# Overlapping the end of the expert score pass with the start of the value pass, and sharing the final output sums among three engines

A Trainium2 kernel in raw Bass, reviewed for correctness before it was run.

## The reference

~~~python
import jax, jax.numpy as jnp
from jax import lax
import numpy as np
D_MODEL = 1024
BATCH = 1
SEQ = 256
DEPTH = 1
DEC_BATCH = 8
DEC_SEQ = 4
PAST_LEN = 256
PAGE_SIZE = 128
N_HEADS = 8
HEAD_DIM = D_MODEL // N_HEADS
N_KV_HEADS = 2
GROUP = N_HEADS // N_KV_HEADS
N_IDX_HEADS = 8
IDX_DIM = 64
TOPK_MAX = 256
Q_BLOCK = 128
D_CONV = D_MODEL
CONV_WIDTH = 31
N_SUBKEYS = 128
N_EXPERTS = N_SUBKEYS * N_SUBKEYS
PEER_HEADS = 8
PEER_KEY_DIM = 256
PEER_HALF = PEER_KEY_DIM // 2
PEER_TOPK = 16
PEER_CHUNK = 256
N_ADA = 6
EPS = 1e-6
NEG_INF = -1e30
SPLITS = (N_HEADS * HEAD_DIM, N_KV_HEADS * HEAD_DIM, N_KV_HEADS * HEAD_DIM,
          N_IDX_HEADS * IDX_DIM, IDX_DIM, N_IDX_HEADS, 2 * D_CONV, 2 * D_MODEL)
D_IN = sum(SPLITS)
F32 = jnp.float32
kernel_name = 'dsa_conformer_peer_adaln_decode_step'
def rms_norm(x, g):
    xf = x.astype(F32)
    y = xf * lax.rsqrt(jnp.mean(xf * xf, axis=-1, keepdims=True) + EPS)
    return (y * g.astype(F32)).astype(x.dtype)
def layer_norm(x, g, b):
    xf = x.astype(F32)
    xc = xf - jnp.mean(xf, axis=-1, keepdims=True)
    y = xc * lax.rsqrt(jnp.mean(xc * xc, axis=-1, keepdims=True) + EPS)
    return (y * g.astype(F32) + b.astype(F32)).astype(x.dtype)
def alibi_slopes():
    return jnp.exp2(-8.0 * jnp.arange(1, N_HEADS + 1, dtype=F32) / N_HEADS)
def ada_mod(c, w_ada, b_ada):
    m = jax.nn.silu(c) @ w_ada + b_ada
    return jnp.split(m[:, None, :], N_ADA, axis=-1)
def take_rows(a, idx):
    return jax.vmap(lambda ab, ib: ab[ib])(a, idx)
def sparse_attn_block(q, qi, wi, q_pos, ki_all, topk, gather_kv, slopes):
    n, tq = q.shape[:2]
    L = ki_all.shape[1]
    s = jnp.einsum('nthd,nsd->nths', qi.astype(F32), ki_all.astype(F32)) * (IDX_DIM ** -0.5)
    iscore = jnp.einsum('nths,nth->nts', jax.nn.relu(s), wi.astype(F32)) * (N_IDX_HEADS ** -0.5)
    causal = jnp.arange(L, dtype=jnp.int32)[None, :] <= q_pos[:, None]
    iscore = jnp.where(causal[None], iscore, NEG_INF)
    _, idx = lax.top_k(iscore, topk)
    valid = idx <= q_pos[None, :, None]
    k_sel, v_sel = gather_kv(idx)
    qg = q.reshape(n, tq, N_KV_HEADS, GROUP, HEAD_DIM).astype(F32)
    logits = jnp.einsum('ntvgd,ntjvd->ntvgj', qg, k_sel.astype(F32)) * (HEAD_DIM ** -0.5)
    dist = (q_pos[None, :, None] - idx).astype(F32)
    logits = logits - slopes.reshape(N_KV_HEADS, GROUP)[None, None, :, :, None] * dist[:, :, None, None, :]
    logits = jnp.where(valid[:, :, None, None, :], logits, NEG_INF)
    p = jax.nn.softmax(logits, axis=-1)
    out = jnp.einsum('ntvgj,ntjvd->ntvgd', p, v_sel.astype(F32))
    return out.reshape(n, tq, N_HEADS * HEAD_DIM).astype(q.dtype)
def prompt_attention(q, k, v, qi, ki, wi):
    b, s = q.shape[:2]
    nblk = s // Q_BLOCK
    topk = min(TOPK_MAX, s // 4)
    slopes = alibi_slopes()
    def gather_kv(idx):
        return take_rows(k, idx), take_rows(v, idx)
    def blocks(a):
        return jnp.swapaxes(a.reshape((b, nblk, Q_BLOCK) + a.shape[2:]), 0, 1)
    pos = jnp.arange(s, dtype=jnp.int32).reshape(nblk, Q_BLOCK)
    out = lax.map(lambda a: sparse_attn_block(a[0], a[1], a[2], a[3], ki, topk, gather_kv, slopes),
                  (blocks(q), blocks(qi), blocks(wi), pos))
    return jnp.swapaxes(out, 0, 1).reshape(b, s, N_HEADS * HEAD_DIM)
def sample_attention(q, k, v, qi, ki, wi, cache_k, cache_v, cache_idx_k, page_table):
    bd, t = q.shape[:2]
    page = cache_k.shape[1]
    past = page_table.shape[1] * page
    ki_past = cache_idx_k[page_table].reshape(bd, past, IDX_DIM)
    ki_all = jnp.concatenate([ki_past, ki.astype(ki_past.dtype)], axis=1)
    topk = min(TOPK_MAX, (past + t) // 4)
    def gather_kv(idx):
        in_past = (idx < past)[..., None, None]
        pidx = jnp.minimum(idx, past - 1)
        phys = jnp.take_along_axis(page_table, (pidx // page).reshape(bd, -1), axis=1).reshape(idx.shape)
        off = pidx % page
        nidx = jnp.clip(idx - past, 0, t - 1)
        return (jnp.where(in_past, cache_k[phys, off], take_rows(k, nidx)),
                jnp.where(in_past, cache_v[phys, off], take_rows(v, nidx)))
    q_pos = past + jnp.arange(t, dtype=jnp.int32)
    return sparse_attn_block(q, qi, wi, q_pos, ki_all, topk, gather_kv, alibi_slopes())
def conv_branch(u, left, w_dw, b_dw, ln_g, ln_b, w_conv_out):
    a, g = jnp.split(u, 2, axis=-1)
    z = a * jax.nn.sigmoid(g)
    zp = jnp.concatenate([left.astype(z.dtype), z], axis=1)
    y = lax.conv_general_dilated(zp, w_dw[:, None, :].astype(z.dtype), (1,), 'VALID',
                                 dimension_numbers=('NWC', 'WIO', 'NWC'),
                                 feature_group_count=D_CONV) + b_dw
    y = jax.nn.silu(layer_norm(y, ln_g, ln_b))
    return y @ w_conv_out, zp[:, zp.shape[1] - (CONV_WIDTH - 1):]
def peer(h, w_q_peer, sub_keys1, sub_keys2, u_emb, v_emb):
    shape = h.shape
    flat = h.reshape(-1, shape[-1])
    m = flat.shape[0]
    nch = -(-m // PEER_CHUNK)
    flat = jnp.pad(flat, ((0, nch * PEER_CHUNK - m), (0, 0))).reshape(nch, PEER_CHUNK, shape[-1])
    n_cand = PEER_TOPK * PEER_TOPK
    def chunk(xc):
        qh = (xc @ w_q_peer).astype(F32).reshape(PEER_CHUNK, PEER_HEADS, 2, PEER_HALF)
        s1 = jnp.einsum('chd,kd->chk', qh[:, :, 0], sub_keys1.astype(F32))
        s2 = jnp.einsum('chd,kd->chk', qh[:, :, 1], sub_keys2.astype(F32))
        v1, i1 = lax.top_k(s1, PEER_TOPK)
        v2, i2 = lax.top_k(s2, PEER_TOPK)
        cand_s = (v1[..., :, None] + v2[..., None, :]).reshape(PEER_CHUNK, PEER_HEADS, n_cand)
        cand_id = (i1[..., :, None] * N_SUBKEYS + i2[..., None, :]).reshape(PEER_CHUNK, PEER_HEADS, n_cand)
        top_s, top_j = lax.top_k(cand_s, PEER_TOPK)
        eid = jnp.take_along_axis(cand_id, top_j, axis=-1)
        gate = jax.nn.softmax(top_s, axis=-1)
        act = jax.nn.gelu(jnp.einsum('chkd,cd->chk', u_emb[eid], xc).astype(F32))
        return jnp.einsum('chk,chkd->cd', (gate * act).astype(v_emb.dtype), v_emb[eid])
    out = lax.map(chunk, flat).reshape(-1, shape[-1])[:m]
    return out.reshape(shape).astype(h.dtype)
def trunk_layer(x, c, attn_fn, conv_left, p):
    shift1, scale1, gate1, shift2, scale2, gate2 = ada_mod(c, p['w_ada'], p['b_ada'])
    n, t, _ = x.shape
    h = rms_norm(x, p['g_norm1']) * (1 + scale1) + shift1
    points = np.cumsum(SPLITS)[:-1].tolist()
    q, k, v, qi, ki, wi, u_conv, gates = jnp.split(h @ p['w_in'], points, axis=-1)
    q = rms_norm(q.reshape(n, t, N_HEADS, HEAD_DIM), p['g_q'])
    k = rms_norm(k.reshape(n, t, N_KV_HEADS, HEAD_DIM), p['g_k'])
    v = v.reshape(n, t, N_KV_HEADS, HEAD_DIM)
    qi = qi.reshape(n, t, N_IDX_HEADS, IDX_DIM)
    attn = attn_fn(q, k, v, qi, ki, wi)
    conv_out, conv_state = conv_branch(u_conv, conv_left, p['w_dw'], p['b_dw'],
                                       p['ln_g'], p['ln_b'], p['w_conv_out'])
    g_attn, g_conv = jnp.split(jax.nn.sigmoid(gates), 2, axis=-1)
    merged = g_attn * (attn @ p['w_o_attn']) + g_conv * conv_out
    x = x + gate1 * (merged @ p['w_out'])
    h2 = rms_norm(x, p['g_norm2']) * (1 + scale2) + shift2
    x = x + gate2 * peer(h2, p['w_q_peer'], p['sub_keys1'], p['sub_keys2'], p['u_emb'], p['v_emb'])
    return x, k, v, ki, conv_state
def setup_inputs(seed: int = 0) -> dict:
    key = jax.random.key(seed)
    ks = jax.random.split(key, 32)
    n_pages = PAST_LEN // PAGE_SIZE
    n_used = DEC_BATCH * n_pages
    n_pool = n_used + (n_used + 3) // 4
    def nrm(k, shape, s=1.0):
        return s * jax.random.normal(k, shape, F32)
    page_table = jax.random.permutation(ks[6], n_pool)[:n_used].reshape(DEC_BATCH, n_pages).astype(jnp.int32)
    return {
        'x_prompt': nrm(ks[0], (BATCH, SEQ, D_MODEL)),
        'x_sample': nrm(ks[1], (DEC_BATCH, DEC_SEQ, D_MODEL)),
        'cache_k': nrm(ks[2], (n_pool, PAGE_SIZE, N_KV_HEADS, HEAD_DIM)),
        'cache_v': nrm(ks[3], (n_pool, PAGE_SIZE, N_KV_HEADS, HEAD_DIM)),
        'cache_idx_k': nrm(ks[4], (n_pool, PAGE_SIZE, IDX_DIM)),
        'state_conv': nrm(ks[5], (DEC_BATCH, CONV_WIDTH - 1, D_CONV), 0.5),
        'page_table': page_table,
        'c_prompt': nrm(ks[7], (BATCH, D_MODEL)),
        'c_sample': nrm(ks[8], (DEC_BATCH, D_MODEL)),
        'w_ada': nrm(ks[9], (D_MODEL, N_ADA * D_MODEL), 0.5 * D_MODEL ** -0.5),
        'b_ada': nrm(ks[10], (N_ADA * D_MODEL,), 0.01),
        'g_norm1': 1.0 + nrm(ks[11], (D_MODEL,), 0.01),
        'g_norm2': 1.0 + nrm(ks[12], (D_MODEL,), 0.01),
        'w_in': nrm(ks[13], (D_MODEL, D_IN), D_MODEL ** -0.5),
        'g_q': 1.0 + nrm(ks[14], (HEAD_DIM,), 0.01),
        'g_k': 1.0 + nrm(ks[15], (HEAD_DIM,), 0.01),
        'w_o_attn': nrm(ks[16], (N_HEADS * HEAD_DIM, D_MODEL), (N_HEADS * HEAD_DIM) ** -0.5),
        'w_dw': nrm(ks[17], (CONV_WIDTH, D_CONV), CONV_WIDTH ** -0.5),
        'b_dw': nrm(ks[18], (D_CONV,), 0.01),
        'ln_g': 1.0 + nrm(ks[19], (D_CONV,), 0.01),
        'ln_b': nrm(ks[20], (D_CONV,), 0.01),
        'w_conv_out': nrm(ks[21], (D_CONV, D_MODEL), D_CONV ** -0.5),
        'w_out': nrm(ks[22], (D_MODEL, D_MODEL), D_MODEL ** -0.5),
        'w_q_peer': nrm(ks[23], (D_MODEL, PEER_HEADS * PEER_KEY_DIM), D_MODEL ** -0.5),
        'sub_keys1': nrm(ks[24], (N_SUBKEYS, PEER_HALF), PEER_HALF ** -0.5),
        'sub_keys2': nrm(ks[25], (N_SUBKEYS, PEER_HALF), PEER_HALF ** -0.5),
        'u_emb': nrm(ks[26], (N_EXPERTS, D_MODEL), D_MODEL ** -0.5),
        'v_emb': nrm(ks[27], (N_EXPERTS, D_MODEL), 0.25),
    }
def reference(x_prompt, x_sample, cache_k, cache_v, cache_idx_k, state_conv, page_table, c_prompt, c_sample,
              w_ada, b_ada, g_norm1, g_norm2, w_in, g_q, g_k, w_o_attn, w_dw, b_dw, ln_g, ln_b,
              w_conv_out, w_out, w_q_peer, sub_keys1, sub_keys2, u_emb, v_emb):
    p = {'w_ada': w_ada, 'b_ada': b_ada, 'g_norm1': g_norm1, 'g_norm2': g_norm2, 'w_in': w_in,
         'g_q': g_q, 'g_k': g_k, 'w_o_attn': w_o_attn, 'w_dw': w_dw, 'b_dw': b_dw, 'ln_g': ln_g,
         'ln_b': ln_b, 'w_conv_out': w_conv_out, 'w_out': w_out, 'w_q_peer': w_q_peer,
         'sub_keys1': sub_keys1, 'sub_keys2': sub_keys2, 'u_emb': u_emb, 'v_emb': v_emb}
    def sample_attn(q, k, v, qi, ki, wi):
        return sample_attention(q, k, v, qi, ki, wi, cache_k, cache_v, cache_idx_k, page_table)
    y_prompt, y_sample = x_prompt, x_sample
    for _ in range(DEPTH):
        prompt_left = jnp.zeros((x_prompt.shape[0], CONV_WIDTH - 1, D_CONV), x_prompt.dtype)
        y_prompt, k_p, v_p, ki_p, conv_p = trunk_layer(y_prompt, c_prompt, prompt_attention, prompt_left, p)
        y_sample, k_s, v_s, ki_s, conv_s = trunk_layer(y_sample, c_sample, sample_attn, state_conv, p)
    return (y_prompt, y_sample, k_p, v_p, ki_p, conv_p, k_s, v_s, ki_s, conv_s)
_drawn_inputs = setup_inputs
def setup_inputs(seed=0):
    import zlib
    import numpy as np
    out = dict(_drawn_inputs(seed))
    spreads = {}
    factors = {'b_ada': 3.874,
     'g_norm1': 3.939,
     'g_norm2': 22.595,
     'g_q': 8.0,
     'g_k': 5.618,
     'b_dw': 8.0,
     'ln_g': 31.136,
     'ln_b': 31.692}
    for name, (base, spread) in spreads.items():
        noise = np.random.default_rng([zlib.crc32(name.encode()), seed]).standard_normal(out[name].shape)
        drawn = base * np.exp(spread * noise) if base else spread * noise
        out[name] = __import__('jax').numpy.asarray(drawn.astype(out[name].dtype))
    for name, factor in factors.items():
        out[name] = (out[name] * factor).astype(out[name].dtype)
    return out
~~~

## The kernel before

This version passed the check below.

Parts that the change does not touch are left out, as marked.

~~~python
from contextlib import ExitStack
import numpy as np
import concourse.bass as bass
from concourse import mybir
P = 128
D = 1024
KC = D // P
TP, NSEQ, TD = 256, 8, 4
TS = NSEQ * TD
T = TP + TS
NQ = TP // P
NT = NQ + 1
NG = 1 + NSEQ
H, KV = 8, 2
HG = H // KV
IH, ID = 8, 64
CW = 31
LEFT = CW - 1
PAGE, NPAGES = 128, 2
PAST = PAGE * NPAGES
PROMPT_TOPK = TP // 4
SAMPLE_TOPK = (PAST + TD) // 4
NSUB, PH, PTOP = 128, 8, 16
EPS = 1e-6
NEG = -1e30
TAKEN = -3e38
R = 4
ADA_COLS = 512
NGRP = 6 * D // ADA_COLS
NFIRST = 2 * D // ADA_COLS
CG = ADA_COLS // P
QK_SCALE = P ** -0.5
IDX_SCALE = ID ** -0.5
HEAD_SCALE = IH ** -0.5
VW = KV * P + IH
CONV = [(kind, k) for k in range(KC) for kind in ("conv_a", "conv_g")]
LINEAR = (CONV[:12] + [("ki", 0)] + [("qi", n) for n in range(4)] + CONV[12:]
# ... lines 38 to 42 left out
TILE, NLIN = {}, NFIRST * R
# ... lines 44 to 46 left out
NTILES = NLIN + 2 * NSUB
FIRST = [2, 0, 3, 1]
CW_ADA = 32
# ... lines 50 to 61 left out
HEAD = LINEAR[:LINEAR.index(("gate_a", 0))]
# ... lines 63 to 65 left out
HEAD = spread(HEAD, 0, 16, 2)
GATE_A = spread([("gate_a", n) for n in range(KC)], 16, 8)
GATE_B = [("gate_b", n) for n in range(KC)]
MERGE = []
for n in range(KC):
    MERGE += [("ada", NGRP - 2 + n // R, n % R), ("conv_out", n)]
    if n == 0:
        MERGE.append(("turn", NGRP - 3))
    if n == 4:
        MERGE.append(("turn", NGRP - 2))
REST = [("turn", NGRP - 1)] + [(kind, n) for kind, m in (("attn_out", KC), ("out", KC), ("peer_q", 2 * PH))
                               for n in range(m)]
PLAN = HEAD + GATE_A + GATE_B + MERGE + REST
def at_of(key):
    return TILE[key[:2]] + key[2] if key[0] == "ada" else TILE[key]
POS = {("ada", g, s): i * R + s for i, g in enumerate(FIRST) for s in range(R)}
LOADS = [g * R + s for g in FIRST for s in range(R)]
for key in PLAN:
    if key[0] not in ("v", "turn"):
        POS[key] = len(LOADS)
        LOADS.append(at_of(key))
assert len(LOADS) == NLIN and sorted(LOADS) == list(range(NLIN))
MIXED = TP // 4
BEFORE = 44
SOFTMAX = 20
TURN = BEFORE - R
AFTER = NSUB - MIXED - BEFORE
assert BEFORE % R == 0 and MIXED % R == 0 and AFTER % R == 0 and NSUB % R == 0
NWIDE = 8
assert NWIDE % R == 0 and NWIDE + R <= NFIRST * R
def loaded(pos):
    return 16 * ((pos - NWIDE) // R + 1)
def slot_of(c):
    return (NLIN + c) % R
def loads_before(c):
    return (NLIN + c - NWIDE) // R
BANKED = [key for key in PLAN if key[0] not in ("conv_a", "ada")]
NBANK = 2
BANK = {key: n % NBANK for n, key in enumerate(BANKED)}
ACT_EVAC, n_evac = {}, 0
for key in BANKED:
    if key[0] in ("ki", "qi", "v", "gate_a", "gate_b", "turn", "peer_q"):
        n_evac += 1
        ACT_EVAC[key] = n_evac
# ... lines 110 to 112 left out
STAGES = [("gate_a", "gate_b"), ("conv_out",), ("attn_out",), ("out",), ("peer_q",)]
CUT = [key for key in PLAN if any(key[0] in kinds for kinds in STAGES)]
QK = [("k", n) for n in range(KV)] + [("q", n) for n in range(H)]
QK_AT = 3
def tokens(t):
    return (slice(t * P, t * P + P), P) if t < NQ else (slice(TP, T), TS)
def build(nc, a):
    f32, f32r, bf16 = mybir.dt.float32, mybir.dt.float32r, mybir.dt.bfloat16
    i32, u32 = mybir.dt.int32, mybir.dt.uint32
    ALU, ACT, AX = mybir.AluOpType, mybir.ActivationFunctionType, mybir.AxisListType
    with ExitStack() as ctx:
        def sb(name, *shape, dt=f32):
            return ctx.enter_context(nc.sbuf_tensor(name, [P] + list(shape), dt))
        def sem(name):
            return ctx.enter_context(nc.semaphore(name))
# ... lines 128 to 131 left out
        NBIG = NSUB * T
        big = sb("big", NBIG)
        with ExitStack() as before_gates:
            def sb_early(name, *shape, dt=f32):
                return before_gates.enter_context(nc.sbuf_tensor(name, [P] + list(shape), dt))
# ... lines 137 to 259 left out
        tail.at = NSUB * TP
        rows_a = tail.take(2, D)
        rows = [rows_a[:, 0], rows_a[:, 1], big[:, 18 * TP:18 * TP + D]]
        NROW = len(rows)
        s_pick = rows_a[:, 0, 0:3 * PH * PTOP].rearrange("p (w k) -> p w k", w=3).bitcast(u32)
        s_sum = tail.take(D)
        act_odd = tail.take(R, TP)
        NHOT = 4
        parts = sb("parts", 4, TP)
        act = sb("act", 2, T)
        gate2 = sb("gate2", KC, NG)
        hot1 = sb("hot1", NHOT, 2, P, dt=f32r)
        hot2 = sb("hot2", NHOT, P, dt=f32r)
        act_bs = [parts[:, :, :], act_odd]
        pick_at = sb("pick_at", 3, TS, dt=u32)
        pick_gate = pick_at[:, 2].bitcast(f32)
        pick_act = sb("pick_act", TS)
        fold = sb("fold", TS)
        wr = rhs_parts[:, :, :].rearrange("p a n -> p (a n)")[:, 0:4 * TP].rearrange("p (s a t) -> p s a t", a=2, t=TP)
        end = Region(big, NBIG)
        xe = end.take(KC, T)
        ye = end.take(KC, T)
        assert end.at <= 18 * TP
        dtmp = s_sum[:, 0:KC * TS]
        act_dram = nc.dram_tensor("act_dram", [P, NSUB, TP], f32, kind="Internal").ap()
        s_act_dram = nc.dram_tensor("s_act_dram", [NSUB * P * TS, 1], f32, kind="Internal").ap()
        s_act_rows = s_act_dram.rearrange("(c p t) o -> c p (t o)", p=P, t=TS)
        x_dram = nc.dram_tensor("x_dram", [P, KC, T], f32, kind="Internal").ap()
        ps = [ctx.enter_context(nc.psum_tensor(f"ps{b}", [P, 512], f32)) for b in range(8)]
        lin, adab, stb, pa = ps[0:NBANK], ps[2], ps[3], ps[4:8]
        iota_ps = ps[7][:, 0:P]
        tile_loaded = [sem(f"tile_loaded{s}") for s in range(R)]
        wide_loaded = [sem(f"wide_loaded{n}") for n in range(NWIDE)]
        tile_done = sem("tile_done")
        v_done = sem("v_done")
        u_done = sem("u_done")
        bank_done = sem("bank_done")
        o_done = sem("o_done")
        hi_ready = sem("hi_ready")
        lo_ready = sem("lo_ready")
        hi_used = sem("hi_used")
        act_stored = [sem(f"act_stored{s}") for s in range(2)]
        act_loaded = [sem(f"act_loaded{s}") for s in range(2)]
        s_picked = sem("s_picked")
        s_picks_in = sem("s_picks_in")
        s_weighted = sem("s_weighted")
        row_in = [sem(f"row_in{s}") for s in range(NROW)]
        row_zero = sem("row_zero")
        row_summed = sem("row_summed")
        s_folded = sem("s_folded")
        y_half = sem("y_half")
        s_scaled = sem("s_scaled")
        x_stored = sem("x_stored")
        x_loaded = sem("x_loaded")
        rhs_hi = sem("rhs_hi")
        rhs_lo = sem("rhs_lo")
        s_rhs_hi = sem("s_rhs_hi")
        s_rhs_lo = sem("s_rhs_lo")
        lin_hi = sem("lin_hi")
        lin_hi_used = sem("lin_hi_used")
        lin_lo = sem("lin_lo")
        hot_used = sem("hot_used")
        w_hi = sem("w_hi")
        w_lo = sem("w_lo")
        conv_stored = sem("conv_stored")
        mask_in = sem("mask_in")
        c_in = sem("c_in")
        inputs = sem("inputs")
        state_in = sem("state_in")
        conv_staged = sem("conv_staged")
# ... lines 330 to 418 left out
        def _(sp):
# ... lines 420 to 444 left out
            def u_turn(g):
                for n in range(R):
                    load_expert(g * R + n, n)
                    sp.wait_ge(gelued, g * R + (n + 1))
                    sp.dma_start(act_dram[:, bass.ds(g * R + n, 1), :].rearrange("p o t -> p (o t)"), act[:, n % 2, 0:TP])\
                        .then_inc(act_stored[n % 2], 16)
                    sp.dma_start(s_act_rows[bass.ds(g * R + n, 1)].rearrange("o p t -> (o p) t"), act[:, n % 2, TP:T])\
                        .then_inc(act_stored[n % 2], 16)
            with sp.Fori(0, NSUB // R - 2) as g:
                u_turn(g)
            sp.wait_ge(gate_copied, 2 * MIXED)
            for s in range(2):
                sp.wait_ge(act_stored[s], 32 * (NSUB // 2 - R))
            for b in range(2):
                sp.dma_start(act_bs[b], act_dram[:, b * R:(b + 1) * R, :]).then_inc(act_loaded[b], 16)
            sp.wait_ge(s_picked, 2)
            for q4 in range(4):
                sp.dma_start(pick_at[q4 * TS:(q4 + 1) * TS], s_pick[0:TS, :, q4 * TS:(q4 + 1) * TS])\
                    .then_inc(s_picks_in, 16)
            with sp.Fori(NSUB // R - 2, NSUB // R) as g:
                u_turn(g)
            for s in range(2):
                sp.wait_ge(act_stored[s], 32 * NSUB // 2)
            def v_turn(g, b):
                sp.wait_ge(w_lo, g * R)
                sp.dma_start(act_bs[b], act_dram[:, bass.ds(g * R + R, R), :]).then_inc(act_loaded[b], 16)
                for n in range(R):
                    load_expert(g * R + (NSUB + n), n)
            for n in range(R):
                load_expert(NSUB + n, n)
            with sp.Fori(0, 5) as g2:
                v_turn(g2 * 2 + 1, 0)
                v_turn(g2 * 2 + 2, 1)
            sp.dma_start(xe, x_dram).then_inc(x_loaded, 16)
            with sp.Fori(5, NSUB // (2 * R) - 1) as g2:
                v_turn(g2 * 2 + 1, 0)
                v_turn(g2 * 2 + 2, 1)
            sp.wait_ge(s_scaled, 2)
            for half in range(2):
                ks = slice(half * KC // 2, (half + 1) * KC // 2)
                sp.wait_ge(y_out, ks.stop)
                sp.dma_start(a["yT"][:, ks], ye[:, ks]).then_inc(stored, 16)
            sp.wait_ge(stored, 16 * 6)
        @block.gpsimd
        def _(pool):
            pool.dma_start(pages[0:1, :], a["pages"]).then_inc(pages_in, 16)
            nc.gpsimd.memset(cs, 0.0).then_inc(zeroed, 1)
            nc.gpsimd.memset(ones[:, :], 1.0).then_inc(zeroed, 1)
            nc.gpsimd.memset(eps, EPS).then_inc(zeroed, 1)
            nc.gpsimd.memset(zp[:, :, 0:LEFT], 0.0).then_inc(zeroed, 1)
            nc.gpsimd.memset(pick_head, 0.0).then_inc(zeroed, 1)
            pool.wait_ge(zeroed, 5)
            nc.gpsimd.memset(pick_head[:, len(QK) - 1:len(QK)], 1.0).then_inc(zeroed, 1)
            pool.wait_ge(mod_turned, 2)
            pool.dma_start(v_w, a["v_w"]).then_inc(vw_in, 16)
            for dst, src in ((dist_w, "dist"), (causal_w, "causal")):
                pool.dma_start(dst, a[src]).then_inc(mask_in, 16)
            pool.wait_ge(rhs_hi, KC)
            nc.gpsimd.tensor_tensor(rhs_parts[:, 1], hT[:, :, :].rearrange("p k t -> p (k t)"),
                                    rhs_parts[:, 0].bitcast(f32), ALU.subtract).then_inc(rhs_lo, KC)
            pool.wait_ge(conv_staged, 2)
# ... lines 506 to 518 left out
            pool.wait_ge(conv_stored, 32)
            nc.gpsimd.memset(s_q, 0.0).then_inc(s_q_zero, 1)
            for dst, src in ((alibi_past, "alibi_past"), (alibi_new[0:TS], "alibi_new"), (own[0:TS], "own")):
                pool.dma_start(dst, a[src]).then_inc(attn_in, 16)
# ... lines 523 to 542 left out
            for n in range(R):
                cut_low(n, n, u_done, n - 1 if n >= 2 else None)
            with pool.Fori(1, NSUB // R) as g:
                for n in range(R):
                    cut_low(g * R + n, n, u_done, g * R + (n - 1))
            value_rows = a["stream"].rearrange("c p n -> (c p) n")
            def gather_row(j):
# ... lines 550 to 552 left out
            def gather_score(j):
                pool.indirect_dma_start(pick_act[:, j:j + 1], None, s_act_dram,
                                        bass.IndirectOffsetOnAxis(ap=pick_at[:, 1, j:j + 1], axis=0))\
                    .then_inc(row_in[j % NROW], 16)
            pool.wait_ge(gate_copied, 2 * MIXED)
            nc.gpsimd.memset(s_sum, 0.0).then_inc(row_zero, 1)
            pool.wait_ge(s_picks_in, 64)
            for j in range(2):
                gather_row(j)
            for s in range(2):
                pool.wait_ge(act_stored[s], 32 * NSUB // 2)
            for j in range(TS):
                if j == 2:
                    pool.wait_ge(weighted, 18 + D // TP)
                if j >= NROW:
                    pool.wait_ge(row_summed, j - NROW + 1)
                if j >= 2:
                    gather_row(j)
                gather_score(j)
        @block.scalar
        def _(eng):
            def square_all(src, *ready):
                eng.wait_ge(*ready)
                nc.scalar.activation(xn[:, :, :], src[:, :, :], ACT.Square).then_inc(squares, 1)
            def root(value):
                eng.wait_ge(stats, value)
                nc.scalar.activation(rstd, stb[:, 0:T], ACT.Sqrt, bias=eps, scale=1.0 / D).then_inc(stat_r, 1)
            eng.dma_start(cT, a["cT"]).then_inc(c_in, 16)
            eng.dma_start(x[:, :, :], a["xT"]).then_inc(inputs, 16)
            for dst, src in ((ident[:, :], "ident"), (iota_f, "iota"), (gnorm[:, :, :], "gnorm"), (badaT, "badaT")):
                eng.dma_start(dst, a[src]).then_inc(consts, 16)
            eng.wait_ge(c_in, 16)
            eng.wait_ge(zeroed, 1)
            nc.scalar.activation(cs[:, :, 0:NG], cT, ACT.Sigmoid).then_inc(c_sig, 1)
            square_all(x, inputs, 16)
            eng.wait_ge(zeroed, 6)
            root(1)
            for dst, src in ((staged_s, "stateT"), (wdw, "wdw"), (cvec, "cvec"), (qkg, "qkg")):
                eng.dma_start(dst, a[src]).then_inc(conv_in, 16)
            for i in range(NFIRST):
                eng.wait_ge(tile_done, (i + 1) * R)
                nc.scalar.activation(m_row[:, i], lin[i % 2][:, 0:P], ACT.Copy).then_inc(ada_copied, 1)
            def group_copy(g):
                eng.wait_ge(tile_done, POS["ada", g, R - 1] + 1)
                if g >= NFIRST + 2:
                    eng.wait_ge(group_turned, g - NFIRST - 1)
                nc.scalar.activation(m_row2[:, g % 2], adab[:, 0:P], ACT.Copy).then_inc(ada_copied, 1)
            def turned_copy(g):
                key = ("turn", g)
                eng.wait_ge(group_turned, g - NFIRST + 1)
                nc.scalar.activation(mod[:, g // 2, g % 2 * CG:(g % 2 + 1) * CG],
                                     lin[BANK[key]][:, 0:P].rearrange("p (c g) -> p c g", g=CW_ADA)[:, :, 0:NG],
                                     ACT.Copy).then_inc(act_evac, 1)
            def evac(key, dst, func=ACT.Copy):
                eng.wait_ge(tile_done, POS[key] + 1)
                nc.scalar.activation(dst, lin[BANK[key]][:, 0:T], func).then_inc(act_evac, 1)
            def cut_tile(key):
                n, at = CUT.index(key), POS[key]
                eng.wait_ge(tile_loaded[at % R], loaded(at))
                if n >= 2:
                    eng.wait_ge(lin_hi_used, n - 1)
                    eng.wait_ge(lin_lo, n - 1)
                nc.scalar.activation(split[:, n % 2, 0], ring[:, at % R, :], ACT.Copy).then_inc(lin_hi, 1)
            def cut_rhs(src, ready, each):
                for k in range(KC):
                    if k == 0 or each:
                        eng.wait_ge(ready, max(1, each * (k + 1)))
                    nc.scalar.activation(rhs_parts[:, 0, k * T:(k + 1) * T], src[:, k], ACT.Copy).then_inc(rhs_hi, 1)
            cut_rhs(hT, h_ready, 3)
            eng.wait_ge(conv_in, 64)
            nc.scalar.activation(zs[:, :, :, 0:LEFT], staged_s, ACT.Copy).then_inc(state_in, 1)
            def load_page(n):
                page = eng.value_load(pages[0:1, n:n + 1], min_val=0, max_val=a["cache_k"].shape[0] - 1)
# ... lines 626 to 628 left out
            for key in HEAD:
# ... lines 630 to 652 left out
                else:
# ... lines 654 to 658 left out
                    if key == ("q", 3):
                        eng.wait_ge(z_ready, 2 * KC)
                        nc.scalar.activation(staged_s, zs[:, :, :, TD:TD + LEFT], ACT.Copy).then_inc(conv_staged, 1)
                        nc.scalar.activation(staged_p, zp[:, :, TP:TP + LEFT], ACT.Copy).then_inc(conv_staged, 1)
            cut_tile(("gate_a", 1))
            eng.wait_ge(conv_stored, 32)
# ... lines 665 to 691 left out
            for par in range(2):
                cols = slice(par * 128, par * 128 + 128)
                nc.scalar.activation(s_relu[:, :, cols], pa[par][:, 0:256].rearrange("p (m b) -> p m b", m=NPAGES),
                                     ACT.Relu, scale=IDX_SCALE).then_inc(s_relued, 1)
                nc.scalar.activation(n_relu[0:TS, cols], pa[par][0:TS, 256:384], ACT.Relu, scale=IDX_SCALE)\
                    .then_inc(s_relued, 1)
# ... lines 698 to 706 left out
            for n in range(NQ * H + 2):
# ... lines 708 to 720 left out
                if 1 <= n <= NQ * H:
# ... lines 722 to 724 left out
                    if m >= 2:
                        eng.wait_ge(mixed, m - 1)
                    nc.scalar.activation(prT[:, m % 2, 0:keys], pa[2][:, 0:keys], ACT.Copy).then_inc(turned_copied, 1)
                if n >= 2:
                    m = n - 2
# ... lines 730 to 766 left out
            eng.wait_ge(h2_ready, 1)
            nc.scalar.activation(hi_all[:, :, TP:T], h2[:, :, TP:T], ACT.Copy).then_inc(s_rhs_hi, 1)
            for k in range(KC):
                eng.wait_ge(h2_ready, k + 2)
# ... lines 771 to 773 left out
            for n in range(2 * PH):
# ... lines 775 to 777 left out
                if n % 4 == 3:
                    for t in range(NT):
# ... lines 780 to 782 left out
                        nc.scalar.activation(sc[0:rows, t, n - 3:n + 1],
                                             pa[m % 4][0:rows, :].rearrange("p (a b) -> p a b", b=NSUB), ACT.Copy)\
                            .then_inc(pscore_copied, 1)
            def cut_high(c, n, loaded, first=False):
                eng.wait_ge(tile_loaded[slot_of(n)], loaded)
                if not first:
                    eng.wait_ge(hi_used, c - 1)
                    eng.wait_ge(lo_ready, c - 1)
                nc.scalar.activation(split[:, n % 2, 0], ring[:, slot_of(n), :], ACT.Copy).then_inc(hi_ready, 1)
            def gelu(c, n, first=False):
                eng.wait_ge(u_done, c + 1)
                if not first:
                    eng.wait_ge(act_stored[n % 2], 32 * (c // 2))
                nc.scalar.activation(act[:, n % 2], ps[n % 2][:, 0:T], ACT.Gelu_apprx_tanh).then_inc(gelued, 1)
            def first_of(n):
                return 16 * (loads_before(n) + 1)
# ... lines 799 to 801 left out
            for c in range(R):
                cut_high(c + 1, (c + 1) % R, first_of((c + 1) % R) + 16 * ((c + 1) // R), c == 0)
                gelu(c, c, c < 2)
            def turn(g, tokens4):
                for n in range(R):
                    m = (n + 1) % R
                    cut_high(g * R + (n + 1), m, g * 16 + (first_of(m) + 16 * ((n + 1) // R)))
                    eng.wait_ge(u_done, g * R + (n + 1))
                    eng.wait_ge(act_stored[n % 2], g * 64 + 32 * (n // 2))
                    nc.scalar.activation(act[:, n % 2], ps[n % 2][:, 0:T], ACT.Gelu_apprx_tanh).then_inc(gelued, 1)
                    if tokens4:
                        for pair in range(2):
                            eng.wait_ge(hot_used, g * (2 * R) + (2 * (n - BEFORE) + pair + 1))
                            both = ps[2 + 2 * (n % 2) + pair][:, :].rearrange("p (t a i) -> p a i t", t=2, a=2)
                            nc.scalar.activation(gate_mat[:, :, bass.ds(g * (4 * R) + (4 * (n - BEFORE) + 2 * pair), 2)],
                                                 both[:, 0], ACT.Copy).then_inc(gate_high, 1)
            with eng.Fori(1, SOFTMAX // R) as g:
                turn(g, False)
            for t in range(NT):
                rows = tokens(t)[1]
                eng.wait_ge(top_max, t + 1)
                nc.scalar.activation(tv[0:rows, t], tv[0:rows, t], ACT.Exp).then_inc(top_exp, 1)
            with eng.Fori(SOFTMAX // R, TURN // R) as g:
                turn(g, False)
            for n in range(3):
                eng.wait_ge(picks_turned, n + 1)
                nc.scalar.activation(parts[:, n].bitcast(f32r) if n == 2 else parts[:, n], pa[n][:, 0:TP], ACT.Copy)\
                    .then_inc(picks_copied, 1)
            turn(TURN // R, False)
            with eng.Fori(BEFORE // R, (BEFORE + MIXED) // R) as g:
                turn(g, True)
            with eng.Fori((BEFORE + MIXED) // R, NSUB // R) as g:
                turn(g, False)
            def v_turn(g, b, first=False, last=False):
                for n in range(R):
                    eng.wait_ge(weighted, g * R + (n + 1))
                    if not first or n >= 2:
                        eng.wait_ge(o_done, g * R + (n - 1))
                    nc.scalar.activation(wr[:, n % 2, 0], act_bs[b][:, n], ACT.Copy).then_inc(w_hi, 1)
                    m = (n + 1) % R
                    if not (last and n == R - 1):
                        cut_high(g * R + (NSUB + n + 1), m, g * 16 + (first_of(m) + 16 * (NSUB // R + (n + 1) // R)))
            eng.wait_ge(u_done, NSUB)
            v_turn(0, 0, first=True)
            v_turn(1, 1)
            with eng.Fori(1, NSUB // (2 * R) - 1) as g2:
                v_turn(g2 * 2, 0)
                v_turn(g2 * 2 + 1, 1)
            v_turn(NSUB // R - 2, 0)
            v_turn(NSUB // R - 1, 1, last=True)
        @block.vector
        def _(dve):
            V = nc.vector
            steps = [0]
            def step(ins):
                steps[0] += 1
                ins.then_inc(dve_step, 1)
            def settle(back=0):
                dve.wait_ge(dve_step, steps[0] - back)
            def root(n):
                dve.wait_ge(stat_r, n)
                step(V.reciprocal(rstd, rstd))
                settle()
            def over_chunks(v):
                return v.unsqueeze(1).to_broadcast([P, KC, T])
            def wide(v):
                return v.unsqueeze(2).to_broadcast([P, NSEQ, TD])
            dve.wait_ge(c_sig, 1)
            V.tensor_tensor(cs[:, :, 0:NG], cs[:, :, 0:NG], cT, ALU.mult).then_inc(c_silu, 1)
# ... lines 871 to 876 left out
            for half in range(2):
                ks = slice(half * CG, (half + 1) * CG)
                dve.wait_ge(mod_turned, half + 1)
                scale, shift = (pa[half][:, i * P:(i + 1) * P].rearrange("p (c g) -> p c g", g=CW_ADA)[:, :, 0:NG]
# ... lines 881 to 1112 left out
            low_rhs(ga, 3)
            dve.wait_ge(act_evac, ACT_EVAC["turn", NGRP - 1])
            later = mod[:, 2:6].rearrange("p a k g -> p (a k) g")
            step(V.tensor_tensor(later, later, badaT[:, 2 * KC:6 * KC].unsqueeze(2).to_broadcast([P, 4 * KC, NG]), ALU.add))
# ... lines 1117 to 1265 left out
            def gate_sum(g, pair, odd):
# ... lines 1267 to 1269 left out
                V.tensor_tensor(gates, both[:, 1], gates, ALU.add).then_inc(gate_copied, 1)
            def token_pairs(g, odd, first=False):
                for pair in range(2):
                    if not first:
# ... lines 1274 to 1284 left out
            for pair in range(2):
                dve.wait_ge(hot_used, 2 * (MIXED - 1) + pair + 1)
                gate_sum(MIXED - 1, pair, 1)
            dve.wait_ge(gate_copied, 2 * MIXED)
            def weights(g2, b, n):
                dve.wait_ge(act_loaded[b], g2 * 16 + 16)
                V.tensor_tensor(act_bs[b][:, n], act_bs[b][:, n],
                                gate_mat[:, bass.ds(g2 * (2 * R) + (b * R + n), 1)].rearrange("p o t -> p (o t)"),
                                ALU.mult).then_inc(weighted, 1)
            def low(c, b, n):
                dve.wait_ge(w_hi, c + 1)
                V.tensor_tensor(wr[:, n % 2, 1], act_bs[b][:, n], wr[:, n % 2, 0].bitcast(f32), ALU.subtract)\
                    .then_inc(w_lo, 1)
            def value_low(c, n, used, value):
                dve.wait_ge(hi_ready, c + (NSUB + 1))
                dve.wait_ge(used, value)
                V.tensor_tensor(split[:, n % 2, 1], ring[:, slot_of(n), :], split[:, n % 2, 0].bitcast(f32),
                                ALU.subtract).then_inc(lo_ready, 1)
            def scale_pick(j, turn, slot):
                col = bass.ds(j, 1)
                dve.wait_ge(row_in[slot], turn * 32 + 32)
                V.tensor_tensor(pick_act[:, col], pick_act[:, col], pick_gate[:, col], ALU.mult).then_inc(s_weighted, 1)
            def add_row(j, slot):
# ... lines 1308 to 1312 left out
            ADDS = (1, 4, 6)
            def v_turns(g2, first=False, last=False, sparse=None, adds=ADDS):
                for i in range(2 * R):
                    b, n = divmod(i, R)
# ... lines 1317 to 1330 left out
            SPARSE, TURNS = 3, TS // NROW
            v_turns(0, first=True)
            with dve.Fori(1, SPARSE) as g2:
                v_turns(g2)
            dve.wait_ge(row_zero, 1)
            v_turns(SPARSE, sparse=0)
            with dve.Fori(SPARSE + 1, SPARSE + TURNS) as g2:
                v_turns(g2, sparse=g2 - SPARSE)
            v_turns(SPARSE + TURNS, sparse=TURNS, adds=ADDS[:TS % NROW])
            with dve.Fori(SPARSE + TURNS + 1, NSUB // (2 * R) - 1) as g2:
                v_turns(g2)
            v_turns(NSUB // (2 * R) - 1, last=True)
            dve.wait_ge(x_loaded, 16)
            def first_half(k):
                dve.wait_ge(bank_done, k + 1)
                V.scalar_tensor_tensor(ye[:, k, 0:TP], ps[k][:, 0:TP], gate2[:, k, 0:1], xe[:, k, 0:TP], ALU.mult, ALU.add)\
                    .then_inc(y_half, 1)
            def second_half(k):
                dve.wait_ge(y_half, k + 1)
                V.scalar_tensor_tensor(ye[:, k, 0:TP], ps[k][:, TP:2 * TP], gate2[:, k, 0:1], ye[:, k, 0:TP], ALU.mult,
                                       ALU.add).then_inc(y_out, 1)
            first_half(0)
            for k in range(KC):
                if k + 1 < KC:
                    first_half(k + 1)
                second_half(k)
                if k == 4:
                    dve.wait_ge(s_folded, 1)
                    V.tensor_tensor(dtmp.rearrange("p (k b t) -> p k b t", b=NSEQ, t=TD),
                                    ps[0][:, 0:KC * TS].rearrange("p (k b t) -> p k b t", b=NSEQ, t=TD),
                                    gate2[:, :, 1:NG].unsqueeze(3).to_broadcast([P, KC, NSEQ, TD]), ALU.mult)\
                        .then_inc(s_scaled, 1)
                    dve.wait_ge(s_scaled, 1)
                    V.tensor_tensor(ye[:, :, TP:T], dtmp.rearrange("p (k c) -> p k c", c=TS), xe[:, :, TP:T], ALU.add)\
                        .then_inc(s_scaled, 1)
        @block.tensor
        def _(pe):
            MM = nc.tensor.matmul
            def sums(src, out, n):
                for k in range(n):
                    last = MM(out[:, 0:T], ones[:, :], src[:, k], start=(k == 0), stop=(k == n - 1))
                return last
            def linear(key, rhs, chunk_ready=None):
                if key[0] == "conv_a":
                    bank = pa[key[1] % 4]
                    if key[1] >= 4:
                        pe.wait_ge(z_ready, 2 * (key[1] - 4) + 2)
                else:
                    bank = lin[BANK[key]]
                    free(BANKED.index(key))
# ... lines 1381 to 1402 left out
            def linear_cut(key, *halves):
# ... lines 1404 to 1408 left out
                for half in halves or range(2):
# ... lines 1410 to 1420 left out
                    for k in range(half * KC // 2, (half + 1) * KC // 2):
                        if first:
                            pe.wait_ge(rhs_lo, stage * KC + k + 1)
                        last = MM(out, hi[:, k], h_lo[:, k], start=False, stop=False)
                last.then_inc(lin_hi_used, 1) if 1 in (halves or range(2)) else None
                if halves == (0,):
                    return
# ... lines 1428 to 1682 left out
            pe.wait_ge(pscore_copied, 4 * NT)
            def scores(c, n, first=False, gates=None):
                pe.wait_ge(hi_ready, c + 1)
                if not first:
                    pe.wait_ge(gelued, c - 1)
                u_hi, u_lo = (split[:, n % 2, part].rearrange("p (k m) -> p k m", m=P) for part in range(2))
                out = ps[n % 2][:, 0:T]
# ... lines 1690 to 1696 left out
                for k in range(KC):
                    last = MM(out, u_lo[:, k], h_hi[:, k], start=False, stop=(k == KC - 1))
                last.then_inc(u_done, 1)
                if gates:
                    gates(1)
# ... lines 1702 to 1712 left out
            for n in range(R):
                scores(TURN + n, n)
            def gate_tokens(q, n, pair, first=False):
                if not first:
                    pe.wait_ge(gate_copied, q * 2 + (pair - 3))
                pe.wait_ge(hot_ready, q * 2 + (pair + 1))
                for j in range(2):
                    s = 2 * pair + j
                    last = MM(ps[2 + 2 * (n % 2) + pair][:, j * 2 * P:(j + 1) * 2 * P], hot2[:, s],
                              hot1[:, s].rearrange("p a i -> p (a i)"), start=True, stop=True)
                last.then_inc(hot_used, 1)
            for n in range(R):
                scores(BEFORE + n, n, gates=lambda pair: gate_tokens(n, n, pair, n < 2))
            with pe.Fori(1, MIXED // R) as g:
                for n in range(R):
                    scores(g * R + (BEFORE + n), n, gates=lambda pair: gate_tokens(g * R + n, n, pair))
            with pe.Fori((BEFORE + MIXED) // R, NSUB // R) as g:
                for n in range(R):
                    scores(g * R + n, n)
            def outputs(c, n, first=False, last=False):
                v = [split[:, n % 2, part].rearrange("p (k m) -> p k m", m=P) for part in range(2)]
                w_both = wr[:, n % 2].rearrange("p a t -> p (a t)")
                def high(k):
                    return MM(ps[k][:, 0:2 * TP], v[0][:, k], w_both, start=first, stop=last)
                def lower(k):
                    return MM(ps[k][:, 0:TP], v[1][:, k], wr[:, n % 2, 0], start=False, stop=False)
                pe.wait_ge(hi_ready, c + (NSUB + 1))
                pe.wait_ge(w_lo, c + 1)
                if last:
                    pe.wait_ge(lo_ready, c + (NSUB + 1))
                    for k in range(KC):
                        lower(k)
                        high(k).then_inc(bank_done, 1)
                        if k == 4:
                            samples()
                    return
                for k in range(KC):
                    ins = high(k)
                ins.then_inc(hi_used, 1)
                pe.wait_ge(lo_ready, c + (NSUB + 1))
                for k in range(KC):
                    ins = lower(k)
                ins.then_inc(o_done, 1)
            def samples():
                pe.wait_ge(row_summed, TS)
                pe.wait_ge(y_out, 1)
                for k in range(KC):
                    ins = MM(ps[0][:, k * TS:(k + 1) * TS], s_sum[:, k * P:(k + 1) * P], fold[:, :], start=True, stop=True)
                ins.then_inc(s_folded, 1)
            pe.wait_ge(gelued, NSUB)
            pe.wait_ge(gate_copied, 2 * MIXED)
            for n in range(R):
                outputs(n, n, first=n == 0)
            with pe.Fori(1, NSUB // R - 1) as g:
                for n in range(R):
                    outputs(g * R + n, n)
            for n in range(R):
                outputs(NSUB - R + n, n, last=n == R - 1)
def constants():
    p, s = np.arange(P), np.arange(TP)
    pos = (np.arange(NQ)[None, :] * P + p[:, None])[:, :, None]
    dist = (pos - s).astype(np.float32)[:, NQ - 1]
    slope = 2.0 ** (-8.0 * np.arange(1, H + 1) / H)
    t4 = np.arange(TD)
    key = np.arange(NPAGES)[None, :] * P + p[:, None]
    past = -slope[:, None] * (PAST + t4 - key[:, :, None, None])
    past = np.broadcast_to(past[:, :, None], (P, NPAGES, NSEQ, H, TD))
    ts = np.arange(TS)
# ... lines 1781 to 1831 left out
OUTS = {"yT": (P, KC, T), "kT": (P, KV, T), "v_prompt": (P, NQ, KV * P), "v_sample": (TS, KV * P), "kiT": (ID, T),
        "convpT": (P, KC, LEFT), "convsT": (P, KC, NSEQ, LEFT)}
def kernel(**inputs):
# ... lines 1835 to 1839 left out
    for name, m in arrays.items():
        aps[name] = nc.dram_tensor(f"in_{name}", m.shape, mybir.dt.from_np(m.dtype), kind="ExternalInput").ap()
    for name, shape in OUTS.items():
        aps[name] = nc.dram_tensor(f"out_{name}", shape, mybir.dt.float32, kind="ExternalOutput").ap()
# ... lines 1844 to 1855 left out
~~~

## The change

The change removes idle time at two seams of the expert phase. The weight operand `wr` moves from `rhs_parts` to the spent `hot1`, so ACT can round the first two weight tiles before the last score turn. PE can then open the value banks one GELU earlier, leaving bank 1 until last. At the tail, ACT scales the second half of each odd bank into `y_low` and Pool adds it to `ye`, while DVE keeps the first halves and the even banks. The softmax exponentials also move from turn 5 to turn 7, so that ACT waits less for `top_max`.

~~~diff
--- before.py
+++ after.py
@@ -86,9 +86,9 @@
         LOADS.append(at_of(key))
 assert len(LOADS) == NLIN and sorted(LOADS) == list(range(NLIN))
 MIXED = TP // 4
 BEFORE = 44
-SOFTMAX = 20
+SOFTMAX = 28
 TURN = BEFORE - R
 AFTER = NSUB - MIXED - BEFORE
 assert BEFORE % R == 0 and MIXED % R == 0 and AFTER % R == 0 and NSUB % R == 0
 NWIDE = 8
@@ -274,12 +274,13 @@
         pick_at = sb("pick_at", 3, TS, dt=u32)
         pick_gate = pick_at[:, 2].bitcast(f32)
         pick_act = sb("pick_act", TS)
         fold = sb("fold", TS)
-        wr = rhs_parts[:, :, :].rearrange("p a n -> p (a n)")[:, 0:4 * TP].rearrange("p (s a t) -> p s a t", a=2, t=TP)
+        wr = hot1[:, :, :, :].rearrange("p n a i -> p (n a i)").rearrange("p (s a t) -> p s a t", a=2, t=TP)
         end = Region(big, NBIG)
         xe = end.take(KC, T)
         ye = end.take(KC, T)
+        y_low = act[:, :, 0:TP]
         assert end.at <= 18 * TP
         dtmp = s_sum[:, 0:KC * TS]
         act_dram = nc.dram_tensor("act_dram", [P, NSUB, TP], f32, kind="Internal").ap()
         s_act_dram = nc.dram_tensor("s_act_dram", [NSUB * P * TS, 1], f32, kind="Internal").ap()
@@ -307,8 +308,10 @@
         row_zero = sem("row_zero")
         row_summed = sem("row_summed")
         s_folded = sem("s_folded")
         y_half = sem("y_half")
+        y_scaled_low = sem("y_scaled_low")
+        y_odd = sem("y_odd")
         s_scaled = sem("s_scaled")
         x_stored = sem("x_stored")
         x_loaded = sem("x_loaded")
         rhs_hi = sem("rhs_hi")
@@ -481,9 +484,10 @@
                 v_turn(g2 * 2 + 2, 1)
             sp.wait_ge(s_scaled, 2)
             for half in range(2):
                 ks = slice(half * KC // 2, (half + 1) * KC // 2)
-                sp.wait_ge(y_out, ks.stop)
+                sp.wait_ge(y_out, ks.stop // 2)
+                sp.wait_ge(y_odd, ks.stop // 2)
                 sp.dma_start(a["yT"][:, ks], ye[:, ks]).then_inc(stored, 16)
             sp.wait_ge(stored, 16 * 6)
         @block.gpsimd
         def _(pool):
@@ -568,8 +572,13 @@
                     pool.wait_ge(row_summed, j - NROW + 1)
                 if j >= 2:
                     gather_row(j)
                 gather_score(j)
+            for n in range(KC // 2):
+                k = 2 * n + 1
+                pool.wait_ge(y_half, k + 1)
+                pool.wait_ge(y_scaled_low, n + 1)
+                nc.gpsimd.tensor_tensor(ye[:, k, 0:TP], ye[:, k, 0:TP], y_low[:, n % 2], ALU.add).then_inc(y_odd, 1)
         @block.scalar
         def _(eng):
             def square_all(src, *ready):
                 eng.wait_ge(*ready)
@@ -829,27 +838,40 @@
                     .then_inc(picks_copied, 1)
             turn(TURN // R, False)
             with eng.Fori(BEFORE // R, (BEFORE + MIXED) // R) as g:
                 turn(g, True)
-            with eng.Fori((BEFORE + MIXED) // R, NSUB // R) as g:
+            with eng.Fori((BEFORE + MIXED) // R, NSUB // R - 1) as g:
                 turn(g, False)
+            def weight_high(c, b, n):
+                eng.wait_ge(weighted, c + 1)
+                nc.scalar.activation(wr[:, n % 2, 0], act_bs[b][:, n], ACT.Copy).then_inc(w_hi, 1)
+            for n in range(2):
+                weight_high(n, 0, n)
+            turn(NSUB // R - 1, False)
             def v_turn(g, b, first=False, last=False):
                 for n in range(R):
-                    eng.wait_ge(weighted, g * R + (n + 1))
                     if not first or n >= 2:
                         eng.wait_ge(o_done, g * R + (n - 1))
-                    nc.scalar.activation(wr[:, n % 2, 0], act_bs[b][:, n], ACT.Copy).then_inc(w_hi, 1)
+                        weight_high(g * R + n, b, n)
                     m = (n + 1) % R
                     if not (last and n == R - 1):
                         cut_high(g * R + (NSUB + n + 1), m, g * 16 + (first_of(m) + 16 * (NSUB // R + (n + 1) // R)))
-            eng.wait_ge(u_done, NSUB)
             v_turn(0, 0, first=True)
             v_turn(1, 1)
             with eng.Fori(1, NSUB // (2 * R) - 1) as g2:
                 v_turn(g2 * 2, 0)
                 v_turn(g2 * 2 + 1, 1)
             v_turn(NSUB // R - 2, 0)
             v_turn(NSUB // R - 1, 1, last=True)
+            for s in range(2):
+                eng.wait_ge(act_stored[s], 32 * NSUB // 2)
+            for n in range(KC // 2):
+                k = 2 * n + 1
+                eng.wait_ge(bank_done, k + 1)
+                if n >= 2:
+                    eng.wait_ge(y_odd, n - 1)
+                nc.scalar.activation(y_low[:, n % 2], ps[k][:, TP:2 * TP], ACT.Copy, scale=gate2[:, k, 0:1])\
+                    .then_inc(y_scaled_low, 1)
         @block.vector
         def _(dve):
             V = nc.vector
             steps = [0]
@@ -1352,9 +1374,10 @@
             first_half(0)
             for k in range(KC):
                 if k + 1 < KC:
                     first_half(k + 1)
-                second_half(k)
+                if k % 2 == 0:
+                    second_half(k)
                 if k == 4:
                     dve.wait_ge(s_folded, 1)
                     V.tensor_tensor(dtmp.rearrange("p (k b t) -> p k b t", b=NSEQ, t=TD),
                                     ps[0][:, 0:KC * TS].rearrange("p (k b t) -> p k b t", b=NSEQ, t=TD),
@@ -1745,9 +1768,11 @@
                         high(k).then_inc(bank_done, 1)
                         if k == 4:
                             samples()
                     return
-                for k in range(KC):
+                for k in (0, *range(2, KC), 1) if first else range(KC):
+                    if first and k == 1:
+                        pe.wait_ge(gelued, NSUB)
                     ins = high(k)
                 ins.then_inc(hi_used, 1)
                 pe.wait_ge(lo_ready, c + (NSUB + 1))
                 for k in range(KC):
@@ -1758,9 +1783,9 @@
                 pe.wait_ge(y_out, 1)
                 for k in range(KC):
                     ins = MM(ps[0][:, k * TS:(k + 1) * TS], s_sum[:, k * P:(k + 1) * P], fold[:, :], start=True, stop=True)
                 ins.then_inc(s_folded, 1)
-            pe.wait_ge(gelued, NSUB)
+            pe.wait_ge(gelued, NSUB - 1)
             pe.wait_ge(gate_copied, 2 * MIXED)
             for n in range(R):
                 outputs(n, n, first=n == 0)
             with pe.Fori(1, NSUB // R - 1) as g:
~~~

## The check

The check is the build for the chip, then a run in the instruction-level simulator with its race detector on. The run must end, and the outputs must be finite and agree with the reference within bounds. The ways it can end:

A. it passes
B. a data race: two accesses to the same memory (SBUF, PSUM or DRAM) that nothing orders, a PSUM bank conflict among them
C. a semaphore race: a wait that different increments can meet, or an increment or clear that is not ordered with a wait and can change what the wait sees
D. deadlock or hang: instructions wait on each other for ever, whether the build finds the cycle, the simulator stops, or the run times out
E. NaN or inf turns up in an output or on the way
F. wrong values: finite, but they differ from the reference by more than the check allows
G. a read of memory that was never written or still holds another tile's data, or an access out of bounds
H. the build refuses the kernel: no space, an operand or instruction that the hardware rules do not allow, or a check of the builder such as low-precision accumulation
I. the chip stops the program with an error

## The review, before the run

**Odd banks at the tail (least trust).** For k = 1, 3, 5, 7, ACT reads `ps[k][:, TP:2 * TP]` after `eng.wait_ge(bank_done, k + 1)`. DVE `first_half(k)` reads `ps[k][:, 0:TP]` after the same count. Nothing orders the two reads, and both are released by the same increment, so they will probably overlap. The columns are disjoint and neither engine writes, so there is no data hazard. However, both halves lie in one 2 KiB bank, and the Trainium skill's PSUM page counts simultaneous reads by two engines as a collision. If the race detector applies that rule to two reads, this fails. Having ACT wait on `y_half` would close it.

**`lo_ready` handover.** Pool raises it for score tiles and DVE raises it for value tiles. ACT used to wait `u_done, NSUB` before the first `w_hi`. A DVE `low(0)` placed ahead of `value_low(0)` therefore also ordered DVE behind Pool's 128th increment. That wait is gone.
- `value_low(0)` now rests on `hi_ready` 129 and its own `used, value`.
- `hi_ready` 129 implies only `lo_ready` 127.
- With `u_done, NSUB` the handover is ordered. With NSUB - 1, PE's wait for 128 could be met by either engine.
- The call is in a part left out, so this stays open.

**Early `weight_high`.** Before turn 31, ACT needs `weighted` 1 and 2.
- `act_loaded[0]` is issued after turn 29's stores and `gate_copied` 128, so it needs nothing from turn 31.
- A cycle forms only if DVE runs `value_low(0)`, which needs `hi_ready` 129 from turn 31, before `weights` of tile 1.
- The `last` flag of `v_turns` suggests that weights are computed one tile ahead, which avoids the cycle.

**`wr` in `hot1`.** The size is 4·2·128 = 1024 = 2·2·256, and `hot1` is f32r as the operand needs. The last PE read raises `hot_used`. `gate_sum` then raises `gate_copied` to 128, DVE waits for that before `weights`, and ACT waits for `weighted`. This is safe. Reuse from c = 2 waits `o_done` c - 1, which follows PE's last read and DVE's `low`.

**PE opening.** Score 126 used bank 0, and `gelued` 127 frees it. Bank 1 held score 127, is written last, and waits `gelued, NSUB`. Banks 2 to 5 are covered by `gate_copied`. ACT issues `cut_high(128)` before the last GELU, and all that GELU needs from PE is `scores(127)`, which PE has already issued. There is no cycle.

**Tail counts.** `y_out` now reaches 4 and `y_odd` reaches 4.
- SP waits 2 and 2, then 4 and 4, with `ks.stop // 2`.
- `samples()` waits `y_out, 1`, which is still bank 0's second half.
- `samples()` runs before `bank_done` 6, and its `y_out` wait needs only banks 0 and 1, so it does not block.

**`y_low` over `act`.** ACT waits `act_stored` at 32·64 = 2048 on both parities, so every store has read its bytes. Slot reuse at n = 2, 3 waits `y_odd` 1, 2. This is safe.

**Pool's add.** It waits `y_half` k + 1 and `y_scaled_low` n + 1. All its operands are SBUF. DVE's sample add writes `ye[:, :, TP:T]`, which is disjoint.

**`SOFTMAX` = 28.** The ACT loops become 1..7 and 7..10, still ending at `TURN // R` = 10 before the picks are copied. No visible wait value depends on it.

**Numerics and shapes.** The odd banks now scale on ACT and add on Pool, at most a last-bit effect in fp32. `gate2[:, k, 0:1]` is a [P, 1] scale, which ScalarE takes as a per-partition pointer. No unwritten read was found: `y_low` and `wr` are written before use.

Two suspicions stay open: the shared odd banks and the `lo_ready` handover. The shared banks involve reads only, and the handover needs a tight hidden wait. A pass is the single likeliest result, with little margin.

A 0.41, B 0.27, C 0.16, D 0.08, E 0.01, F 0.03, G 0.01, H 0.02, I 0.01

Forecast: A

## The result

The version failed with a semaphore race.

~~~text
SemaphoreRace: DVE (I-5314) increments semaphore 118:lo_ready from 128 to 129 and is not ordered after PE (I-9718)'s wait for it >= 128, which can be met by Pool (I-1021) (incremented it to 128) and also by this update: on hardware the wait may pass after either.
~~~

## The repair

A later version passed the same check. Against the failing version:

~~~diff
--- before.py
+++ after.py
@@ -569,19 +569,18 @@
                 if j == 2:
                     pool.wait_ge(weighted, 18 + D // TP)
                 if j >= NROW:
                     pool.wait_ge(row_summed, j - NROW + 1)
                 if j >= 2:
                     gather_row(j)
                 gather_score(j)
             for n in range(KC // 2):
                 k = 2 * n + 1
-                pool.wait_ge(y_half, k + 1)
                 pool.wait_ge(y_scaled_low, n + 1)
                 nc.gpsimd.tensor_tensor(ye[:, k, 0:TP], ye[:, k, 0:TP], y_low[:, n % 2], ALU.add).then_inc(y_odd, 1)
         @block.scalar
         def _(eng):
             def square_all(src, *ready):
                 eng.wait_ge(*ready)
                 nc.scalar.activation(xn[:, :, :], src[:, :, :], ACT.Square).then_inc(squares, 1)
             def root(value):
                 eng.wait_ge(stats, value)
@@ -860,19 +859,19 @@
             with eng.Fori(1, NSUB // (2 * R) - 1) as g2:
                 v_turn(g2 * 2, 0)
                 v_turn(g2 * 2 + 1, 1)
             v_turn(NSUB // R - 2, 0)
             v_turn(NSUB // R - 1, 1, last=True)
             for s in range(2):
                 eng.wait_ge(act_stored[s], 32 * NSUB // 2)
             for n in range(KC // 2):
                 k = 2 * n + 1
-                eng.wait_ge(bank_done, k + 1)
+                eng.wait_ge(y_half, k + 1)
                 if n >= 2:
                     eng.wait_ge(y_odd, n - 1)
                 nc.scalar.activation(y_low[:, n % 2], ps[k][:, TP:2 * TP], ACT.Copy, scale=gate2[:, k, 0:1])\
                     .then_inc(y_scaled_low, 1)
         @block.vector
         def _(dve):
             V = nc.vector
             steps = [0]
             def step(ins):
@@ -1341,18 +1340,20 @@
                         weights(g2, 0, 0)
                     low(c, b, n)
                     slot = adds.index(i) if sparse is not None and i in adds else None
                     if slot is not None:
                         scale_pick(sparse * NROW + slot, sparse, slot)
                     if i + 1 < 2 * R:
                         weights(g2, (i + 1) // R, (i + 1) % R)
                     elif not last:
                         weights(g2 + 1, 0, 0)
+                    if first and i == 0:
+                        dve.wait_ge(lo_ready, NSUB)
                     value_low(c, n, *((u_done, NSUB - 1 + i) if first and i < 2 else (o_done, c - 1)))
                     if slot is not None:
                         add_row(sparse * NROW + slot, slot)
             SPARSE, TURNS = 3, TS // NROW
             v_turns(0, first=True)
             with dve.Fori(1, SPARSE) as g2:
                 v_turns(g2)
             dve.wait_ge(row_zero, 1)
             v_turns(SPARSE, sparse=0)
~~~

## Which parts matter

Each of these was run through the same check:

- only the part of the repair at lines 578 to 578 (from `pool.wait_ge(y_half, k + 1)`) of the failing version: failed with a semaphore race, as before
- only the part of the repair at lines 869 to 869 (from `eng.wait_ge(bank_done, k + 1)`) of the failing version: failed with a semaphore race, as before
- only the part of the repair at lines 1350 to 1350 (from `value_low(c, n, *((u_done, NSUB - 1 + i) if first and i < 2 else (o_do`) of the failing version: failed with a data race ("PsumBankConflict: PSUM bank conflict (core 0): Activation READ(ps1) and the earlier DVE READ(ps1) both use PSUM bank 1, partitions 0-31, and nothing orders them: the earlier instruction is DVE instruction #2133 and engine Activation is only synchronized with DVE instructions through #2131. Two engines may not access one 2048-byte PSUM bank within the same 32-partition quadrant at the same time, reads included and whether or not their bytes overlap (here partitions 0-127 on DVE and 0-127 on Activation): the bank is one single-ported RAM per partition and ")
- the repair without its part at lines 578 to 578 (from `pool.wait_ge(y_half, k + 1)`) of the failing version: passed the check
- the repair without its part at lines 869 to 869 (from `eng.wait_ge(bank_done, k + 1)`) of the failing version: failed with a data race ("PsumBankConflict: PSUM bank conflict (core 0): Activation READ(ps1) and the earlier DVE READ(ps1) both use PSUM bank 1, partitions 0-31, and nothing orders them: the earlier instruction is DVE instruction #2133 and engine Activation is only synchronized with DVE instructions through #2131. Two engines may not access one 2048-byte PSUM bank within the same 32-partition quadrant at the same time, reads included and whether or not their bytes overlap (here partitions 0-127 on DVE and 0-127 on Activation): the bank is one single-ported RAM per partition and ")
- the repair without its part at lines 1350 to 1350 (from `value_low(c, n, *((u_done, NSUB - 1 + i) if first and i < 2 else (o_do`) of the failing version: failed with a semaphore race, as before

## Why

**The fault.** `lo_ready` changes producer at the seam. Pool raises it for the 128 score tiles: four `cut_low` calls before its loop, then 31 trips of four. DVE raises it for value tiles in `value_low`. PE's wait for 128 is meant for Pool's last increment. It belongs to `scores(g * R + n, n)` at g = 31, n = 3, which is tile 127.

The first DVE increment has these guards:
- `low(0)` waits `dve.wait_ge(w_hi, c + 1)`, so `w_hi` 1.
- `value_low(0)` waits `hi_ready` 129.
- `value_low(0)` also waits `(u_done, NSUB - 1 + i)` with i = 0, so `u_done` 127. That is exactly what reuse of `split` slot 0 needs, since score tile 126 was its last reader.

`hi_ready` 129 comes from the last `cut_high` of ACT's turn 31. That call stands before the turn's `u_done` 128 wait and its own `lo_ready` wait is for 127. None of these guards implies that Pool has made increment 128 or that PE has passed its wait.

Before the change, `w_hi` 1 supplied the missing order. ACT raised it in `v_turn(0, 0, first=True)`, after turn 31 and an explicit wait had both required `u_done` 128. DVE's `low(0)` therefore stood behind `scores(127)`.

The change issues `weight_high(n, 0, n)` before `turn(NSUB // R - 1, False)`, so `w_hi` 1 no longer says anything about tile 127. Deleting `eng.wait_ge(u_done, NSUB)` is not by itself the loss: the final GELU of turn 31 still waits `u_done` 128, and everything in `v_turn` follows it (read from the code, not run).

In the simulated order Pool made 128 and DVE made 129. On another timing DVE could take the count from 127 to 128 and release PE before Pool had finished the low part of tile 127. The tool's message says that on hardware the wait may pass after either; the rest is read from the code.

**A second fault stood behind it.** On an odd bank, ACT's read of `ps[k][:, TP:2 * TP]` and DVE's `first_half(k)` were both released by `bank_done` k + 1. With only the `lo_ready` part repaired, the check fails with PsumBankConflict on ps1, ACT read against DVE read.

**The repair.**
- `dve.wait_ge(lo_ready, NSUB)` before the first `value_low` removes the reported race. DVE has not yet raised the semaphore, so only Pool can meet this wait. After it, PE's wait for 128 always implies Pool's work, whichever increment PE sees. This is a cure. Every run without this part failed with the semaphore race as before.
- `eng.wait_ge(y_half, k + 1)` in place of `bank_done` puts ACT's read after DVE's first half of the same bank, and so after `bank_done` too. This cures the bank conflict. The repair without it failed on that conflict. Alone it leaves the semaphore race.
- Dropping `pool.wait_ge(y_half, k + 1)` has nothing to do with either fault. The repair without it passed. Once ACT waits for `y_half`, `y_scaled_low` already carries that order to Pool.

Moving `wr` to `hot1`, `SOFTMAX = 28`, the place of `y_low` in `act` and PE's bank order stayed unrepaired in versions that passed. The runs do not show how often the wrong order would occur.

## On a chip

The semaphore race could do harm on a chip: if DVE's first increment came before Pool's last, PE could run tile 127 with the low part left in its `split` slot, or one half written, and give slightly wrong scores with no error. That rests on the code, and no run shows it. For the hidden bank conflict, the Trainium skill's PSUM page reports that reads by two engines of one bank and quadrant at the same time raise an error status and mostly return wrong data.

## The review in hindsight

The review found the fault and did not follow it. It wrote "`hi_ready` 129 implies only `lo_ready` 127" and "With NSUB - 1, PE's wait for 128 could be met by either engine", then left the matter open and gave C 0.16.

The value sits in an omitted line, but the printed code pointed to it. Pool's `cut_low(g * R + n, n, u_done, g * R + (n - 1))` asks of `u_done` just c - 1, for the slot's last reader, tile c - 2. The same rule at c = 128 gives `u_done` 127.

It was right that no `u_done, NSUB` wait now stands before the first `w_hi`. The deleted line alone does not explain that: ACT's turn 31 makes the same wait, and the order was lost because `weight_high` now comes before it.

The step that should have ruled out A needed no hidden line. On the odd banks it wrote "If the race detector applies that rule to two reads, this fails". It had just cited the skill page that counts reads against reads as collisions, and had found that nothing orders the two. A run with the semaphore race repaired confirmed the conflict, which the failing version's report did not show. Two open suspicions, one of them already against the page it had cited, did not support a forecast of A.

## What to carry to other kernels

When one semaphore passes from one producer engine to another, check that the new producer's first increment is ordered after the old producer's last, or after every wait meant for it; a guard sized for buffer reuse need not give that. When an increment moves earlier, list everything that its old place ordered, including waits on other engines that lean on it. When work on one PSUM bank is split between two engines, order their accesses even if both only read disjoint columns.
